# Layer A output projection: reordered seven-product (Winograd) schedule, with pre-split combined weights and pre-summed activations staged in DRAM

A Trainium2 kernel in Tile, reviewed for correctness before it was run.

## The reference

~~~python
import math
import jax, jax.numpy as jnp
from jax import lax
import numpy as np
D_MODEL = 1024
BATCH = 1
SEQ = 2048
DEPTH = 2
DEC_BATCH = 8
DEC_SEQ = 4
PAST_LEN = 16384
PAGE_SIZE = 128
N_MIXERS = 2
N_CHUNK_LAYERS = (DEPTH + 1) // 2
N_SSM_LAYERS = DEPTH // 2
CHUNK = 128
EXP_A = 2 * D_MODEL
N_GROUPS_A = 8
GROUP_DIM_A = EXP_A // N_GROUPS_A
EXP_B = D_MODEL
SSM_GROUP = 16
N_GROUPS_B = EXP_B // SSM_GROUP
STATE_P = 64
DT_MIN = 1e-3
DT_MAX = 1e-1
EPS = 1e-6
kernel_name = "hybrid_chunk_gmlp_s5_decode_step"
def rmsnorm(x, g):
    xf = x.astype(jnp.float32)
    y = xf * lax.rsqrt(jnp.mean(xf * xf, axis=-1, keepdims=True) + EPS)
    return (y * g.astype(jnp.float32)).astype(x.dtype)
def layernorm(x, g, b):
    xf = x.astype(jnp.float32)
    mu = jnp.mean(xf, axis=-1, keepdims=True)
    xc = xf - mu
    y = xc * lax.rsqrt(jnp.mean(xc * xc, axis=-1, keepdims=True) + EPS)
    return (y * g.astype(jnp.float32) + b.astype(jnp.float32)).astype(x.dtype)
def chunk_gmlp(h, w_in, ln_g, ln_b, w_s, b_s, w_out):
    bn, seq_len, _ = h.shape
    u, v, z = jnp.split(h @ w_in, 3, axis=-1)
    v = layernorm(v, ln_g, ln_b)
    c = min(seq_len, CHUNK)
    n_chunks = seq_len // c
    mask = jnp.tril(jnp.ones((c, c), dtype=bool))
    ws = jnp.where(mask, w_s[:, :c, :c], 0)
    vc = v.reshape(bn, n_chunks, c, N_GROUPS_A, GROUP_DIM_A)
    s = jnp.einsum('hts,bnshd->bnthd', ws, vc) + jnp.transpose(b_s[:, :c])[None, None, :, :, None]
    gated = u * s.reshape(bn, seq_len, EXP_A) * jax.nn.silu(z)
    return gated @ w_out, v
def zoh(a_re, a_im, log_dt, b_re, b_im):
    dt = jnp.exp(log_dt.astype(jnp.float32))[:, None]
    ar = a_re.astype(jnp.float32)
    ai = a_im.astype(jnp.float32)
    mag = jnp.exp(dt * ar)
    ang = dt * ai
    abar_re = mag * jnp.cos(ang)
    abar_im = mag * jnp.sin(ang)
    nr = abar_re - 1.0
    ni = abar_im
    den = ar * ar + ai * ai
    coef_re = (nr * ar + ni * ai) / den
    coef_im = (ni * ar - nr * ai) / den
    br = b_re.astype(jnp.float32)
    bi = b_im.astype(jnp.float32)
    bbar_re = coef_re[..., None] * br - coef_im[..., None] * bi
    bbar_im = coef_re[..., None] * bi + coef_im[..., None] * br
    return abar_re, abar_im, bbar_re, bbar_im
def _combine(e1, e2):
    a1r, a1i, b1r, b1i = e1
    a2r, a2i, b2r, b2i = e2
    return (a2r * a1r - a2i * a1i,
            a2r * a1i + a2i * a1r,
            a2r * b1r - a2i * b1i + b2r,
            a2r * b1i + a2i * b1r + b2i)
def s5_mixer(h, h0_re, h0_im, w_in, a_re, a_im, log_dt, b_re, b_im, c_re, c_im, d_skip,
             w_glu1, b_glu1, w_glu2, b_glu2, w_out):
    bn, seq_len, _ = h.shape
    xb, z = jnp.split(h @ w_in, 2, axis=-1)
    xg = xb.astype(jnp.float32).reshape(bn, seq_len, N_GROUPS_B, SSM_GROUP)
    abr, abi, bbr, bbi = zoh(a_re, a_im, log_dt, b_re, b_im)
    bu_re = jnp.einsum('blgk,gpk->blgp', xg, bbr)
    bu_im = jnp.einsum('blgk,gpk->blgp', xg, bbi)
    ar = jnp.broadcast_to(abr, bu_re.shape)
    ai = jnp.broadcast_to(abi, bu_re.shape)
    acr, aci, hr, hi = lax.associative_scan(_combine, (ar, ai, bu_re, bu_im), axis=1)
    if h0_re is not None:
        h0r = h0_re.astype(jnp.float32)[:, None]
        h0i = h0_im.astype(jnp.float32)[:, None]
        hr = hr + acr * h0r - aci * h0i
        hi = hi + acr * h0i + aci * h0r
    cr = c_re.astype(jnp.float32)
    ci = c_im.astype(jnp.float32)
    y = jnp.einsum('gkp,blgp->blgk', cr, hr) - jnp.einsum('gkp,blgp->blgk', ci, hi)
    y = y.reshape(bn, seq_len, EXP_B) + d_skip.astype(jnp.float32) * xb.astype(jnp.float32)
    y = jax.nn.gelu(y).astype(h.dtype)
    y = (y @ w_glu1 + b_glu1) * jax.nn.sigmoid(y @ w_glu2 + b_glu2)
    out = (y * jax.nn.silu(z)) @ w_out
    return out, hr[:, -1], hi[:, -1]
def _trunk(x, h0_re, h0_im, norm_pre, norm_post,
           w_in_a, ln_v_g, ln_v_b, w_s, b_s, w_out_a,
           w_in_b, a_re, a_im, log_dt, b_re, b_im, c_re, c_im, d_skip,
           w_glu1, b_glu1, w_glu2, b_glu2, w_out_b):
    v_rows, st_re, st_im = [], [], []
    for i in range(DEPTH):
        j = i // N_MIXERS
        hn = rmsnorm(x, norm_pre[i])
        if i % N_MIXERS == 0:
            out, v = chunk_gmlp(hn, w_in_a[j], ln_v_g[j], ln_v_b[j], w_s[j], b_s[j], w_out_a[j])
            v_rows.append(v)
        else:
            h0r = None if h0_re is None else h0_re[j]
            h0i = None if h0_im is None else h0_im[j]
            out, hr, hi = s5_mixer(hn, h0r, h0i, w_in_b[j], a_re[j], a_im[j], log_dt[j],
                                   b_re[j], b_im[j], c_re[j], c_im[j], d_skip[j],
                                   w_glu1[j], b_glu1[j], w_glu2[j], b_glu2[j], w_out_b[j])
            st_re.append(hr)
            st_im.append(hi)
        x = x + rmsnorm(out, norm_post[i])
    return x, jnp.stack(v_rows), jnp.stack(st_re), jnp.stack(st_im)
def setup_inputs(seed: int = 0) -> dict:
    key = jax.random.key(seed)
    ks = jax.random.split(key, 28)
    f32 = jnp.float32
    nrm = lambda k, s, sc: jax.random.normal(k, s, f32) * sc
    na, nb = N_CHUNK_LAYERS, N_SSM_LAYERS
    n_idx = jnp.arange(STATE_P, dtype=f32)
    return {
        "x_prompt": nrm(ks[0], (BATCH, SEQ, D_MODEL), 1.0),
        "x_sample": nrm(ks[1], (DEC_BATCH, DEC_SEQ, D_MODEL), 1.0),
        "state_ssm_re": nrm(ks[2], (nb, DEC_BATCH, N_GROUPS_B, STATE_P), 0.3),
        "state_ssm_im": nrm(ks[3], (nb, DEC_BATCH, N_GROUPS_B, STATE_P), 0.3),
        "norm_pre": 1.0 + nrm(ks[4], (DEPTH, D_MODEL), 0.02),
        "norm_post": 1.0 + nrm(ks[5], (DEPTH, D_MODEL), 0.02),
        "w_in_a": nrm(ks[6], (na, D_MODEL, 3 * EXP_A), D_MODEL ** -0.5),
        "ln_v_g": 1.0 + nrm(ks[7], (na, EXP_A), 0.02),
        "ln_v_b": nrm(ks[8], (na, EXP_A), 0.01),
        "w_s": nrm(ks[9], (na, N_GROUPS_A, CHUNK, CHUNK), CHUNK ** -0.5),
        "b_s": 1.0 + nrm(ks[10], (na, N_GROUPS_A, CHUNK), 0.1),
        "w_out_a": nrm(ks[11], (na, EXP_A, D_MODEL), EXP_A ** -0.5),
        "w_in_b": nrm(ks[12], (nb, D_MODEL, 2 * EXP_B), D_MODEL ** -0.5),
        "a_re": -0.5 + nrm(ks[13], (nb, N_GROUPS_B, STATE_P), 0.01),
        "a_im": jnp.pi * n_idx + nrm(ks[14], (nb, N_GROUPS_B, STATE_P), 0.01),
        "log_dt": jax.random.uniform(ks[15], (nb, N_GROUPS_B), f32, math.log(DT_MIN), math.log(DT_MAX)),
        "b_re": nrm(ks[16], (nb, N_GROUPS_B, STATE_P, SSM_GROUP), (2 * SSM_GROUP) ** -0.5),
        "b_im": nrm(ks[17], (nb, N_GROUPS_B, STATE_P, SSM_GROUP), (2 * SSM_GROUP) ** -0.5),
        "c_re": nrm(ks[18], (nb, N_GROUPS_B, SSM_GROUP, STATE_P), (2 * STATE_P) ** -0.5),
        "c_im": nrm(ks[19], (nb, N_GROUPS_B, SSM_GROUP, STATE_P), (2 * STATE_P) ** -0.5),
        "d_skip": nrm(ks[20], (nb, EXP_B), 1.0),
        "w_glu1": nrm(ks[21], (nb, EXP_B, EXP_B), EXP_B ** -0.5),
        "b_glu1": nrm(ks[22], (nb, EXP_B), 0.01),
        "w_glu2": nrm(ks[23], (nb, EXP_B, EXP_B), EXP_B ** -0.5),
        "b_glu2": nrm(ks[24], (nb, EXP_B), 0.01),
        "w_out_b": nrm(ks[25], (nb, EXP_B, D_MODEL), EXP_B ** -0.5),
    }
def reference(x_prompt, x_sample, state_ssm_re, state_ssm_im, norm_pre, norm_post,
              w_in_a, ln_v_g, ln_v_b, w_s, b_s, w_out_a,
              w_in_b, a_re, a_im, log_dt, b_re, b_im, c_re, c_im, d_skip,
              w_glu1, b_glu1, w_glu2, b_glu2, w_out_b):
    y_prompt, _, ssm_re_prompt, ssm_im_prompt = _trunk(
        x_prompt, None, None, norm_pre, norm_post,
        w_in_a, ln_v_g, ln_v_b, w_s, b_s, w_out_a,
        w_in_b, a_re, a_im, log_dt, b_re, b_im, c_re, c_im, d_skip,
        w_glu1, b_glu1, w_glu2, b_glu2, w_out_b)
    y_sample, chunk_v_sample, ssm_re_sample, ssm_im_sample = _trunk(
        x_sample, state_ssm_re, state_ssm_im, norm_pre, norm_post,
        w_in_a, ln_v_g, ln_v_b, w_s, b_s, w_out_a,
        w_in_b, a_re, a_im, log_dt, b_re, b_im, c_re, c_im, d_skip,
        w_glu1, b_glu1, w_glu2, b_glu2, w_out_b)
    return (y_prompt, y_sample, chunk_v_sample, ssm_re_prompt, ssm_im_prompt, ssm_re_sample, ssm_im_sample)
_drawn_inputs = setup_inputs
def setup_inputs(seed=0):
    import zlib
    import numpy as np
    out = dict(_drawn_inputs(seed))
    spreads = {}
    factors = {'ln_v_g': 8.027, 'ln_v_b': 16.198, 'a_re': 14.847, 'b_glu1': 6.123, 'b_glu2': 21.65}
    for name, (base, spread) in spreads.items():
        noise = np.random.default_rng([zlib.crc32(name.encode()), seed]).standard_normal(out[name].shape)
        drawn = base * np.exp(spread * noise) if base else spread * noise
        out[name] = __import__('jax').numpy.asarray(drawn.astype(out[name].dtype))
    for name, factor in factors.items():
        out[name] = (out[name] * factor).astype(out[name].dtype)
    return out
~~~

## The kernel before

This version passed the check below.

Parts that the change does not touch are left out, as marked.

~~~python
from contextlib import ExitStack, contextmanager
import numpy as np
import concourse.bass as bass
import concourse.tile as tile
from concourse import mybir
F32 = mybir.dt.float32
F32R = mybir.dt.float32r
I32 = mybir.dt.int32
AF = mybir.ActivationFunctionType
ALU = mybir.AluOpType
PSUM = bass.MemoryType.PSUM
MUL, ADD, SUB = ALU.mult, ALU.add, ALU.subtract
D = 1024
EXP = 2048
NB = 4
TB = 512
NS = 32
TX = TB + NS
AL = 512
TXP = 640
L = 16
NC_ = 128
G = 64
K16 = 16
CW = NC_ + 8
J = L // 2
KO = (0, 4, 1, 5, 2, 6, 3, 7)
EPS = 1e-6
class Trunk:
# ... lines 30 to 34 left out
    def pool(self, name, bufs=1, **kw):
        return self.tc.tile_pool(name=name, bufs=bufs, reuse_waits="tile", **kw)
# ... lines 37 to 41 left out
    def bank(self):
        return self.ps.tile([128, 512], F32, tag="mm", name="mm", bufs=8 - self.na)
    def aux(self):
        return self.ps.tile([128, 512], F32, tag="aux", name="aux", bufs=self.na)
    def mm(self, out, lhsT, rhs, start, stop):
        self.nc.tensor.matmul(out, lhsT, rhs, start=start, stop=stop)
    def mm3(self, out, a, b, first, last):
        self.mm(out, a[0], b[0], first, False)
        self.mm(out, a[0], b[1], False, False)
        self.mm(out, a[1], b[0], False, last)
    def split(self, hi, lo, src, e=None):
        self.nc.scalar.copy(hi, src)
        return (e or self.nc.vector).tensor_tensor(lo, src, hi.bitcast(F32), SUB)
    def weight(self, src, shape):
# ... lines 56 to 62 left out
        st = self.wst.tile([128, n], F32, tag="wst", name="wst")
# ... lines 64 to 66 left out
        hi = pool.tile([128, n], F32R, tag="whi", name="whi", align_bytes=AL)
        lo = pool.tile([128, n], F32R, tag="wlo", name="wlo", align_bytes=AL)
        self.lastv = self.split(hi, lo, st)
        return hi.rearrange(pat, **kw), lo.rearrange(pat, **kw)
    def behind(self):
        return self.tc.issue_after(self.lastv.ins)
    def later(self, out, src):
        with self.tc.issue_after(self.last.ins):
            self.nc.sync.dma_start(out, src)
    def rsqrt(self, out, a, P, n):
        nc = self.nc
        y = out.bitcast(I32)
        t = self.sm.tile([128, 4], F32, tag="nt", name="nt")[:P, :n]
# ... lines 80 to 85 left out
    def rstd(self, ms, P, n):
        rs = self.sm.tile([128, 4], F32, tag="rs", name="rs")[:P, :n]
# ... lines 88 to 90 left out
    def prep_load(self, srcs, P):
        xs = []
        for src in srcs:
            x = self.xp.tile([128, D], F32, tag="x", name="x")[:P]
# ... lines 95 to 97 left out
    def prep(self, xs, P, gbc, hn, col, stk=None):
        nc = self.nc
        n = len(xs)
        ss = self.sm.tile([128, 2, 4], F32, tag="ss", name="ss")[:P, :, :n]
        ms = self.sm.tile([128, 4], F32, tag="ms", name="ms")[:P, :n]
        for i, x in enumerate(xs):
            for h in range(2):
                j = self.xp.tile([128, 512], mybir.dt.bfloat16, tag="junk", name="junk", bufs=1)[:P]
# ... lines 106 to 109 left out
        for i, x in enumerate(xs):
            nc.vector.scalar_tensor_tensor(x, x, rs[:, i:i + 1], gbc[:P], MUL, MUL)
            c = slice(col + i * P, col + i * P + P)
            for h in range(2):
# ... lines 114 to 123 left out
                if stk is not None:
                    for e in range(2):
                        nc.gpsimd.tensor_copy(stk[:, k4, e * P:(e + 1) * P], hn[:, e, k4, c])
    def evac(self, o, h, bk, st):
        self.nc.scalar.copy(o[:, h * 512:h * 512 + 512], bk)
        self.nc.vector.bn_stats(st[:, h], bk)
    def post(self, os, sts, P, gbc, res, dst, fast=False):
        nc = self.nc
        n = len(os)
        mv = self.sm.tile([128, 4, 2], F32, tag="mv", name="mv")[:P, :n]
        ms = self.sm.tile([128, 4], F32, tag="ms", name="ms")[:P, :n]
        xs = []
        for i in range(n):
            x = self.xp.tile([128, D], F32, tag="x", name="xr")[:P]
# ... lines 138 to 148 left out
    def consts(self):
        nc, I = self.nc, self.I
        c = self.cst
        self.ident = c.tile([128, 128], F32, name="ident")
        nc.sync.dma_start(self.ident, I["ident"])
    def consts_a(self, c, tmp):
        nc, I = self.nc, self.I
        self.one = c.tile([128, 128], F32, name="one")
# ... lines 157 to 162 left out
    def load_gpre(self, c, i):
        g = c.tile([128, D], F32, tag="gpre", name="gpre")
        self.nc.sync.dma_start(g, self.I["gpre"][i:i + 1, :].to_broadcast([128, D]))
        return g
    def load_gpost(self, c, i):
        g = c.tile([128, D], F32, tag="gpost", name="gpost")
        self.later(g, self.I["gpost"][i:i + 1, :].to_broadcast([128, D]))
        return g
    def consts_a2(self, c, tmp):
        nc, I = self.nc, self.I
        self.gpost = self.load_gpost(c, 0)
        self.lng = c.tile([128, 16], F32, name="lng")
        self.lnb = c.tile([128, 16], F32, name="lnb")
# ... lines 176 to 178 left out
        for nm, P in (("p", 128), ("s", NS)):
            raw = tmp.tile([128, 8, 128], F32, tag="x", name="wsraw")[:P, :, :P]
            nc.sync.dma_start(raw, I["ws" + nm])
            mk = tmp.tile([128, 8, 128], I32, tag="x", name="mk")[:P, 0, :P]
            nc.sync.dma_start(mk, I["mask" + nm])
            ws = c.tile([128, 8, P], F32, name="ws" + nm)
# ... lines 185 to 187 left out
            bs = tmp.tile([128, 8, 128], F32, tag="x", name="bsbc")[:, :, :P]
            nc.sync.dma_start(bs, I["bs" + nm].rearrange("(o h) t -> o h t", o=1).to_broadcast([128, 8, P]))
            R = c.tile([128, 16, P], F32, name="R" + nm)
# ... lines 191 to 200 left out
        (self.wsp, self.Rp), (self.wss, self.Rs) = out
    def mm_sample(self, out, st, w, first, last):
        self.mm(out, st, w[0], first, False)
        self.mm(out, st, w[1], False, last)
# ... lines 205 to 208 left out
    def v_phase(self, b, hn, hook=None, uhook=None):
# ... lines 210 to 212 left out
        st = self.sm.tile([128, 4, 4, 6], F32, tag="vst", name="vst")
        if smp:
            self.vs = self.smp.tile([128, EXP], F32, name="vs")
            nc.gpsimd.memset(self.vs, 0.0)
            sts = self.smp.tile([NS, 4, 6], F32, name="vsts")
        for n in range(4):
# ... lines 219 to 232 left out
            vq = self.vg.tile([128, 4, 512], F32, tag="vg", name="vq", align_bytes=AL)
            for i in range(4):
                nc.scalar.copy(vq[:, i], bk[i])
                nc.vector.bn_stats(st[:, i, n], bk[i])
            self.vq.append(vq)
            if hook:
# ... lines 239 to 243 left out
        if smp:
            mvs = self.smp.tile([NS, 2], F32, name="mvs")
            rss = self.smp.tile([NS, 1], F32, name="rss")
            nc.vector.bn_aggr(mvs, sts)
            nc.vector.tensor_scalar(mvs[:, 1:2], mvs[:, 1:2], EPS, None, ADD)
            self.rsqrt(rss, mvs[:, 1:2], NS, 1)
            nc.vector.tensor_scalar(self.vs[:NS], self.vs[:NS], mvs[:, 0:1], rss, SUB, MUL)
        mv = self.sm.tile([128, 4, 2], F32, tag="vmv", name="vmv")
        ve = self.sm.tile([128, 4], F32, tag="vve", name="vve")
        rs = self.sm.tile([128, 4], F32, tag="vrs", name="vrs")
        for i in range(4):
            nc.vector.bn_aggr(mv[:, i], st[:, i])
        nc.vector.tensor_scalar(ve, mv[:, :, 1], EPS, None, ADD)
        self.rsqrt(rs, ve, 128, 4)
        self.vst = (mv, rs)
        self.norm_v(0)
    def cv_out(self, h):
        nc, I = self.nc, self.I
        c = slice(h * D, h * D + D)
        cv = self.xp.tile([128, D], F32, tag="x", name="cv")[:NS]
        for op, r in ((MUL, "lngr"), (ADD, "lnbr")):
            gb = self.xp.tile([128, D], F32, tag="x", name="gb")[:NS]
# ... lines 266 to 268 left out
    def norm_v(self, n):
        mv, rs = self.vst
        for i in range(4):
            v = self.vq[n][:, i]
            self.nc.vector.tensor_scalar(v, v, mv[:, i, 0:1], rs[:, i:i + 1], SUB, MUL)
    def cols(self, b):
        return [(0, TB)] if b < NB - 1 else [(0, 256), (256, TX - 256)]
    def fmajor(self, w, hn, cols, ks=range(8)):
        bk = [self.bank() for _ in cols]
# ... lines 278 to 282 left out
    def spill(self, b, q):
        with self.tc.issue_after(self.last.ins):
            self.nc.sync.dma_start(self.gat[b // 2][4 * q:4 * q + 4].rearrange("k p x -> p k x"),
                                   self.gq[q][:, :, :TB])
    def uz_phase(self, b, hn, hook=None):
        nc, I = self.nc, self.I
        smp = b == NB - 1
        cols = self.cols(b)
        self.gq = []
        for db in range(16):
            if hook:
                hook(db)
            if b % 2 == 0 and db in (6, 10, 14):
                self.spill(b, (db - 6) // 4)
            if db % 4 == 0:
                self.gq.append(self.vg.tile([128, 4, TX], F32, tag="vg", name="gq", align_bytes=AL))
            gt = self.gq[-1][:, db % 4]
            wu = self.weight(I["wuz"][db, :, 0], (8, 128))
            u = self.fmajor(wu, hn, cols)
            wz = self.weight(I["wuz"][db, :, 1], (8, 128))
            z = self.fmajor(wz, hn, cols)
            a = self.tmp.tile([128, TX], F32, tag="a", name="a")
# ... lines 305 to 307 left out
            vq = self.vq[db // 4]
            if db % 4 == 1 and db < 12:
                self.norm_v(db // 4 + 1)
            if smp and db in (2, 4):
                self.cv_out(db // 2 - 1)
            d0 = (db % 4) * 128
            s = self.bank()
            for i in range(4):
                self.mm(s[:, i * 128:i * 128 + 128], vq[:, i, d0:d0 + 128], self.wsp[:, db // 2], True, True)
            s3 = s.rearrange("p (i t) -> p i t", i=4)
            g3 = gt[:, 0:TB].rearrange("p (i t) -> p i t", i=4)
            R = self.Rp[:, db:db + 1, :].to_broadcast([128, 4, 128])
            nc.vector.scalar_tensor_tensor(g3, s3, self.lng[:, db:db + 1], R, MUL, ADD)
            n = TB
            if smp:
                s2 = self.bank()[:, :NS]
                self.mm(s2, self.vs[:, db * 128:db * 128 + 128], self.wss[:, db // 2], True, True)
                nc.vector.scalar_tensor_tensor(gt[:, TB:TX], s2, self.lng[:, db:db + 1], self.Rs[:, db], MUL, ADD)
                n = TX
            nc.vector.tensor_tensor(gt[:, :n], gt[:, :n], a[:, :n], MUL)
            if b == 0 and db > 3:
                self.cpow(db - 4)
            elif b == 1:
# ... lines 331 to 334 left out
            elif b == 2:
                if db == 0:
                    tb2 = self.tc.tile_pool(name="tb2", bufs=2, reuse_waits="tile")
# ... lines 338 to 340 left out
                if db == 15:
                    tb2.__exit__(None, None, None)
    def tmajor(self, nk, src, smp, wsrc, emit, last=False, hook=None):
        for h in range(2):
            bk = [self.bank() for _ in range(4 + smp)]
            inner = last and h == 1
            ws = []
            for kp in range(nk // 2):
                if hook:
                    hook(h * (nk // 2) + kp)
                w = self.weight(wsrc[h, kp], (2, 512))
                ws += [(w[0][:, kk], w[1][:, kk]) for kk in range(2)]
                if not inner:
                    for k in (2 * kp, 2 * kp + 1):
                        s, ss = src(k)
                        f, l = k == 0, k == nk - 1
                        for i in range(4):
                            c = slice(i * 128, i * 128 + 128)
                            self.mm3(bk[i], (s[:, 0, c], s[:, 1, c]), ws[k], f, l)
                        if smp:
                            self.mm_sample(bk[4][:64, :], ss, ws[k], f, l)
            if inner:
                if smp:
                    for k in range(nk):
                        self.mm_sample(bk[4][:64, :], src(k)[1], ws[k], k == 0, k == nk - 1)
                    emit(h, bk[4], 4)
                for i in range(4):
                    c = slice(i * 128, i * 128 + 128)
                    for k in range(nk):
                        s = src(k)[0]
                        self.mm3(bk[i], (s[:, 0, c], s[:, 1, c]), ws[k], k == 0, k == nk - 1)
                    emit(h, bk[i], i)
            else:
                for i in range(4 + smp):
                    emit(h, bk[i], i)
    def combine_w(self):
        v, w = self.nc.vector, self.I["woa"]
        held = None
        for s in range(9):
            nxt = None
            if s < 8:
                kp, c = s // 2, slice((s % 2) * 512, (s % 2) * 512 + 512)
                t = self.vg.tile([128, 4, 512], F32, tag="vg", name="tw", align_bytes=AL)
                for i, (h, k) in enumerate(((0, kp), (1, kp), (1, kp + 4), (0, kp + 4))):
                    self.later(t[:, i], w[h, k][:, c])
                nxt = t, kp, c
            if held:
                t, kp, c = held
                b11, b12, b22, b21 = (t[:, i] for i in range(4))
                with self.behind():
                    v.tensor_tensor(b11, b12, b11, SUB)
                    v.tensor_tensor(b12, b22, b12, SUB)
                    v.tensor_tensor(b22, b22, b11, SUB)
                    v.tensor_tensor(b21, b22, b21, SUB)
                self.nc.gpsimd.dma_start(self.wtd[:, kp].rearrange("i p x -> p i x")[:, :, c], t)
            held = nxt
            yield
    def out_pair(self, s, hook):
        nc, I = self.nc, self.I
        v, e = nc.vector, nc.gpsimd
        smp = s == 1
        oc = self.oc = self.tc.tile_pool(name="oc", bufs=2, reuse_waits="tile")
        p = oc.__enter__()
        top = [self.vg.tile([128, 2, D], F32, tag="vg", name="oq", align_bytes=AL) for _ in range(2)]
        bot = [p.tile([128, 2, D], F32, tag="oq", name="oq") for _ in range(2)]
        T, B = ([o[i // 2][:, i % 2] for i in range(4)] for o in (top, bot))
        if smp:
            os_ = self.xp.tile([128, D], F32, tag="x", name="os")[:NS]
        sts = self.sm.tile([128, 4, 4, 6], F32, tag="vst", name="ost").rearrange("p i (h n) x -> p (i h) n x", h=2)
        sts = [sts[:, i] for i in range(8)]
        if smp:
            sts.append(self.sm.tile([128, 2, 6], F32, tag="ost4", name="ost"))
        c0, c1 = slice(0, 512), slice(512, 1024)
        gq = self.gq
        g = lambda k, c=slice(0, TB): gq[k // 4][:, k % 4, c]
        sc = slice(TB, TX)
        def even(k):
            t = p.tile([128, 512], F32, tag="ge", name="ge", bufs=4)
            self.later(t, self.gat[s][k])
            return t
        def s2(k):
            t = even(k)
            e.tensor_tensor(t, g(k), t, SUB)
            v.tensor_tensor(t, t, g(k + 8), ADD)
            return t
        def s3(k):
            t = even(k)
            e.tensor_tensor(t, t, g(k), SUB)
            return t
        def s1(k):
            e.tensor_tensor(g(k), g(k), g(k + 8), ADD)
            return g(k)
        def s4(k):
            t, u = even(k), even(k + 8)
            e.tensor_tensor(t, t, u, ADD)
            v.tensor_tensor(t, t, g(k), SUB)
            return t
        def ssum(k):
            t = self.tmp.tile([128, TX], F32, tag="a", name="a")[:, :NS]
            v.tensor_tensor(t, g(k, sc), g(k + 8, sc), ADD)
            return t
        def fold(b):
            t = self.tmp.tile([128, TX], F32, tag="a", name="a")[:NS, :512]
            self.fold_sample(t, b)
            return t
        def out(i, pr, bk):
            st = lambda r, h, x: v.bn_stats(sts[4 * r + i][:, h], x)
            t0, t1, b0, b1 = T[i][:, c0], T[i][:, c1], B[i][:, c0], B[i][:, c1]
            if pr == 1:
                nc.scalar.copy(t0, bk)
            elif pr == 6:
                v.tensor_tensor(t1, bk, t0, ADD)
            elif pr == 2:
                v.tensor_tensor(t0, bk, t0, ADD)
                st(0, 0, t0)
            elif pr == 7:
                v.tensor_tensor(b1, bk, t1, ADD)
                v.tensor_tensor(b0, b1, b0, SUB)
                st(1, 0, b0)
            elif pr == 5:
                v.tensor_tensor(b1, bk, b1, ADD)
                v.tensor_tensor(t1, bk, t1, ADD)
                st(1, 1, b1)
            elif pr == 3:
                v.tensor_tensor(t1, bk, t1, ADD)
                st(0, 1, t1)
            else:
                nc.scalar.copy(b0, bk)
        def out_s(pr, b):
            if pr == 1:
                self.fold_sample(os_[:, c0], b)
            elif pr == 2:
                v.tensor_tensor(os_[:, c0], os_[:, c0], fold(b), ADD)
                v.bn_stats(sts[8][:NS, 0], os_[:, c0])
            elif pr == 7:
                self.fold_sample(os_[:, c1], b)
            else:
                v.tensor_tensor(os_[:, c1], fold(b), os_[:, c1], SUB)
                v.bn_stats(sts[8][:NS, 1], os_[:, c1])
        low = lambda kp: I["woa"][0, kp]
        wt = lambda i: lambda kp: self.wtd[i, kp]
        plan = ((4, lambda k: g(k + 8), wt(3), None),
                (1, even, low, lambda k: g(k, sc)),
                (6, s2, wt(2), None),
                (7, s3, wt(1), lambda k: g(k, sc)),
                (5, s1, wt(0), None),
                (3, s4, lambda kp: I["woa"][1, kp + 4], ssum),
                (2, lambda k: even(k + 8), lambda kp: I["woa"][0, kp + 4], lambda k: g(k + 8, sc)))
        def rows(r, i0, i1, os):
            b = 2 * s + r
# ... lines 491 to 497 left out
        for n, (pr, a, wsrc, asmp) in enumerate(plan):
# ... lines 499 to 501 left out
            for kp in range(4):
                hook(n * 4 + kp)
                if smp and n == 6:
                    with self.behind():
                        next(fl)
                w = self.weight(wsrc(kp), (2, 512))
                wk = [(w[0][:, kk], w[1][:, kk]) for kk in range(2)]
                ks = (2 * kp, 2 * kp + 1)
                ts = []
                for k in ks:
                    x = a(k)
                    t = self.gs.tile([128, 2, TB], F32R, tag="gs", name="gs", align_bytes=AL)
                    self.split(t[:, 0], t[:, 1], x)
                    ts.append(t)
                    if asmp:
                        y = asmp(k)
                        u = p.tile([128, 2 * NS], F32R, tag="gss", name="gss", align_bytes=256)
                        self.split(u[:, :NS], u[:, NS:], y)
                        self.mm_sample(bs[:64, :], u, wk[k % 2], k == 0, k == 7)
                if asmp and kp == 3:
                    out_s(pr, bs)
                def mm(i, k):
                    c, t = slice(i * 128, i * 128 + 128), ts[k % 2]
                    self.mm3(bk[i], (t[:, 0, c], t[:, 1, c]), wk[k % 2], k == 0, k == 7)
                if kp < 3:
                    for k in ks:
                        for i in range(4):
                            mm(i, k)
                else:
                    for i in range(4):
                        for k in ks:
                            mm(i, k)
                        out(i, pr, bk[i])
        def fin():
            if smp:
                yield from self.post([os_], [sts[8][:NS]], NS, self.gpost, [I["xs"]], [self.x1s])
            yield from rows(0, 0, 4, T)
            if not smp:
                yield from fl
        return fin()
    def prep_jobs(self, b, src, srcs, gbc, pool, tag, step=2, w=None):
        hn = pool.tile([128, 2, 8, w or (TX if b == NB - 1 else TB)], F32R, tag=tag, name="hn",
                       align_bytes=AL if pool is self.hnp else 256)
        jobs = [(lambda i=i: self.prep_load([src[i + e] for e in range(step)], 128),
                 lambda xs, i=i: self.prep(xs, 128, gbc, hn, i * 128)) for i in range(0, 4, step)]
        if b == NB - 1:
            jobs.append((lambda: self.prep_load([srcs], NS), lambda xs: self.prep(xs, NS, gbc, hn, TB)))
        return hn, jobs
    def prep_held(self, b, hn):
        I, held = self.I, []
        jobs = []
        if b == NB - 1:
            jobs.append((lambda: self.prep_load([I["xs"]], NS), lambda xs: self.prep(xs, NS, self.gpre, hn, TB)))
        def rest(xs):
            self.prep(xs, 128, self.gpre, None, 0)
# ... lines 557 to 575 left out
    def layer_a(self):
        I = self.I
        with ExitStack() as s:
            ca = s.enter_context(self.pool("ca"))
            self.vg = s.enter_context(self.pool("vg", 6))
            self.xp = s.enter_context(self.pool("xp", 4))
            self.gs = s.enter_context(self.pool("gs", 3))
            self.tmp = s.enter_context(self.pool("tmp", 2))
            xs0 = self.prep_load([I["xp"][0, 0]], 128)
# ... lines 585 to 587 left out
            for i, (load, rest) in enumerate(jobs):
                if i < 2:
                    self.pre.append(self.weight(I["wv"][0, i], (2, 512)))
                rest(load() if i else xs0)
            self.pin = True
            fin = None
            def vhook(n):
                if b == 2:
                    for _ in range((3, 3, 2, 0)[n]):
                        with self.behind():
                            next(fin)
                if b % 2 and n == 0:
                    self.spill(b - 1, 3)
                if b == 0 and n == 1:
                    with self.tc.issue_after(self.last.ins):
                        self.consts_a2(ca, self.xp)
                if b == 0 and n == 2:
                    with self.tc.issue_after(self.last.ins):
                        self.tables_zoh()
            for b in range(NB):
                if b % 2:
                    self.unhold(hn, held)
                    if b == 3:
                        smp = self.tc.tile_pool(name="smp", bufs=1, reuse_waits="tile")
                        self.smp = smp.__enter__()
                        self.stk = self.smp.tile([128, 8, 2 * NS], F32R, name="stk", align_bytes=AL)
                        for e in range(2):
                            self.nc.gpsimd.tensor_copy(self.stk[:, :, e * NS:e * NS + NS], hn[:, e, :, TB:TX])
                cw = self.combine_w() if b == 1 else None
                self.v_phase(b, hn, vhook, (lambda i: i % 2 == 0 and next(cw)) if cw else None)
                if cw:
                    next(cw)
                if b == 1:
                    self.tables_e()
                if b == 2:
                    self.oc.__exit__(None, None, None)
                if b % 2 == 0:
                    held, jobs = self.prep_held(b + 1, hn)
                    gen = self.steps(jobs)
                    self.uz_phase(b, hn, lambda db: next(gen, None) if db in (8, 10, 12, 13) else None)
                    continue
                self.uz_phase(b, hn)
                if b == 1:
                    self.tb.__exit__(None, None, None)
                    hn, jobs = self.prep_jobs(2, I["xp"][2], None, self.gpre, self.hnp, "hn", 2, TX)
                else:
                    smp.__exit__(None, None, None)
                    g1 = self.load_gpre(ca, 1)
                    hn, jobs = self.prep_jobs(0, self.x1c(0), None, g1, self.hnp, "hn")
                gen = self.steps(jobs)
                fin = self.out_pair(b // 2, lambda i: next(gen, None) if i in (2, 8, 14) else None)
            with self.tc.high_priority(offset=-200):
                for _ in fin:
                    pass
            self.oc.__exit__(None, None, None)
            self.hn1 = [hn]
    def zoh(self, pool, P, lay, nsq):
        nc, I = self.nc, self.I
        v = nc.vector
        ta = pool.tile([128, 16, 64], F32, tag="x", name="zta")[:P]
        tb = pool.tile([128, 16, 64], F32, tag="x", name="ztb")[:P]
        T = [ta[:, i] for i in range(16)] + [tb[:, i] for i in range(16)]
        ar, ai, dt, x, k, r, p, e, s, c, z, den, ki, od, sg, t = T[:16]
        ms = T[16]
        nc.sync.dma_start(ar, I["are" + lay])
        nc.sync.dma_start(ai, I["aim" + lay])
        nc.sync.dma_start(dt, I["ldt" + lay])
        kii, odi, sgi = ki.bitcast(I32), od.bitcast(I32), sg.bitcast(I32)
        RND = 12582912.0
# ... lines 657 to 730 left out
    def tables_zoh(self):
        nc, I = self.nc, self.I
        v = nc.vector
        self.tb = self.tc.tile_pool(name="tb", bufs=1, reuse_waits="tile")
        pool = self.tb.__enter__()
        self.tbp = pool
        self.dT = pool.tile([16, 64], F32, name="dT")
        nc.sync.dma_start(self.dT, I["dT"])
        self.U = U = pool.tile([128, J + 1, 64], F32, name="tbU")
        self.W = W = pool.tile([128, J + 1, 64], F32, name="tbW")
# ... lines 741 to 744 left out
        for n, (ar, ai) in zip((1, 2, 4, 8), sq):
            m = min(n, J + 1 - n)
            sc = self.xp.tile([128, 16, 64], F32, tag="x", name="tsc")[:, :m]
# ... lines 748 to 757 left out
        t = self.xp.tile([128, 16, 64], F32, tag="x", name="tsc")
# ... lines 759 to 764 left out
        for i, nm in enumerate(("brs", "bis")):
            b = self.xp.tile([128, 64, 16], F32, tag="x", name="tbb")
# ... lines 767 to 772 left out
    def tables_e(self):
        nc, v, e = self.nc, self.nc.vector, self.nc.gpsimd
        sq, (Fr, Fi), p = self.zoh(self.xp, 64, "g", 2)
        E = [self.xp.tile([128, 16, 64], F32, tag="x", name="tE")[:64, :J] for _ in range(2)]
        v.tensor_copy(E[0][:, J - 1], Fr)
        v.tensor_copy(E[1][:, J - 1], Fi)
        sct = self.xp.tile([128, 16, 64], F32, tag="x", name="tsc")[:64, :8]
# ... lines 780 to 787 left out
    def cpow(self, c):
# ... lines 789 to 792 left out
        if c % 4 == 0:
            self.cc = []
            for nm in ("crs", "cis"):
                t = tp.tile([128, 8, 16], F32, tag=nm, name=nm, bufs=2)
                self.later(t, I[nm][:, g0:g0 + 8])
                self.cc.append(t)
            bs = tp.tile([128, 8, 16], F32, tag="bs", name="bs", bufs=2)
            nc.gpsimd.dma_start(bs, self.bsd[:, g0:g0 + 8])
            self.bs = tp.tile([128, 8, 48], F32R, tag="bsh", name="bsh", bufs=2)
# ... lines 802 to 804 left out
        o = tp.tile([128, 2, J + 1, 16], F32, tag="co", name="co", bufs=2)
        t = tp.tile([128, 2, J + 1, 16], F32, tag="ct", name="ct")
# ... lines 807 to 815 left out
        if c % 2 == 0:
            self.vt = tp.tile([16, 4, 2 * J - 1, 16], F32, tag="vt", name="vt")
            e.memset(self.vt[:, :, 0:7, :], 0.0)
        oh = tp.tile([128, 2, 2, J * 16], F32R, tag="oh", name="oh", bufs=2)
# ... lines 820 to 838 left out
    def bpow(self, p, fb):
        nc, I = self.nc, self.I
        q = []
        for nm in ("bqr", "bqi"):
            t = p.tile([128, 512], F32, tag=nm, name=nm)
# ... lines 844 to 846 left out
        er = p.tile([128, 512], F32, tag="er", name="er")
        ei = p.tile([128, 512], F32, tag="ei", name="ei")
# ... lines 849 to 851 left out
        o = p.tile([128, 8, 128], F32, tag="bo", name="bo", bufs=2)
        t = self.gs.tile([128, 512], F32, tag="gs", name="bt", align_bytes=AL)
# ... lines 854 to 857 left out
    def layer_b(self, s0):
        with ExitStack() as sr:
            zp = s0.enter_context(self.pool("zp", 2))
            with ExitStack() as s1:
                hb3 = self.yq = s0.enter_context(self.pool("hb3"))
                with ExitStack() as s2:
                    hb2 = s2.enter_context(self.pool("hb2"))
                    with ExitStack() as s3:
# ... lines 866 to 888 left out
                        S = self.hnp.tile([128, 32, 2, CW + 1], F32, tag="hn", name="S",
                                          align_bytes=AL).rearrange("p g r c -> p r g c")
                        self.nc.vector.memset(S[:, :, :, 0], 0.0)
                        with ExitStack() as s4:
# ... lines 893 to 901 left out
                            t1 = sp.tile([128, 2, 2, 4, 64], F32, tag="adv", name="sc", bufs=1)[:, :, :, 0, 0:32]
# ... lines 903 to 926 left out
    def xb_step(self, xf, fb, blocks):
# ... lines 928 to 931 left out
        X = xf.tile([128, 16, ln], F32, tag="X", name="Xf")
# ... lines 933 to 944 left out
    def z_phase(self, zp, blocks, fbs=range(8)):
        nc, I = self.nc, self.I
        for fb in fbs:
            w = self.weight(I["wib"][8 + fb], (8, 128))
            for b in blocks:
                cols = self.cols(b)
                z = zp.tile([128, 16, 32], F32, tag="z", name="z")
                bk = self.fmajor(w, self.hn1[b], cols)
                for (c0, n), o in zip(cols, bk):
                    r = self.relay(z, o, c0, n)
                    if r is not None:
                        zs = zp.tile([128, NS], F32, tag="zs", name="zs", bufs=1)
# ... lines 957 to 963 left out
    def state_in(self, sp, S, u):
        nc = self.nc
        G = sp.tile([128, 2, 4, NC_], F32, tag="G", name="G")
        gl, g0 = 4 * u, (u % 2) * 4
        for gh in range(2):
            fb = u // 2 + 4 * gh
            X = sp.tile([128, 4, 2, CW], F32, tag="X", name="Xi")
            self.load_x(X, fb, g0, 4)
            B = sp.tile([128, 4, 128], F32, tag="B", name="Bi")
# ... lines 973 to 991 left out
    def advance(self, pool, S, gl, n, src, dst):
        v = self.nc.vector
        g, m = slice(gl, gl + 4), NC_ // (2 * n)
        t = pool.tile([128, 2, 2, 4, 64], F32, tag="adv", name="adv", bufs=1)[:, :, :, :, :m]
# ... lines 996 to 1001 left out
    def scan(self, S, t):
        v = self.nc.vector
        t1, t2 = t[:, 0], t[:, 1]
        D = self.dc[3]
# ... lines 1006 to 1010 left out
    def s5_out(self, fp, opa, opb, S):
        nc, I = self.nc, self.I
        stt = nc.vector.scalar_tensor_tensor
        h0 = fp.tile([128, 64, 8], F32, name="h0")
        nc.sync.dma_start(h0, I["h0k"])
        for u in range(16):
# ... lines 1017 to 1019 left out
            T = opa.tile([128, 4, 128], F32, tag="T", name="T", bufs=3)
            nc.sync.dma_start(T, self.td[fb][:, gu:gu + 4])
            X = opa.tile([128, 4, 2, CW], F32, tag="X", name="Xo", bufs=4)
            self.load_x(X, fb, gu, 4)
            Co = opa.tile([128, 4, 128], F32, tag="Co", name="Co")
            nc.sync.dma_start(Co, self.cod[fb].rearrange("p g t k -> p g (t k)")[:, gu:gu + 4])
            if gh == 0:
                G = opa.tile([128, 2, 4, NC_], F32, tag="G", name="Go")
# ... lines 1028 to 1035 left out
            H = opb.tile([128, 4, CW + NC_], F32, tag="H", name="H")
# ... lines 1037 to 1042 left out
            Y = opb.tile([128, 4, CW + NC_], F32, tag="Y", name="Y")
# ... lines 1044 to 1055 left out
    def finals(self, fp, opb, S):
        nc, I = self.nc, self.I
        v = nc.vector
        h0 = fp.tile([128, 2, 32, 8], F32, tag="f", name="h0s")
        nc.sync.dma_start(h0, I["h0s"])
        G = S[:, :, :, NC_ + 1:CW + 1]
        t = opb.tile([128, 2, 2, 4, 64], F32, tag="adv", name="ht", bufs=1)[:, 0, 0].rearrange("p g c -> p (g c)")
        t = t.rearrange("p (g b) -> p g b", b=8)
        hs = fp.tile([128, 2, 32, 8], F32, name="hs")
# ... lines 1065 to 1069 left out
        hp = fp.tile([128, 2, 32], F32, name="hp")
# ... lines 1071 to 1073 left out
        o = fp.tile([128, 512], F32, tag="f", name="hpo")[:64, :128]
# ... lines 1075 to 1080 left out
        o = fp.tile([128, 512], F32, tag="f", name="hso")
        v.tensor_copy(o, b)
        nc.gpsimd.dma_start(self.O["ss"].rearrange("i p n -> p i n"), o.rearrange("p (i n) -> p i n", i=4))
    def layer_c(self):
        nc, I = self.nc, self.I
        with ExitStack() as s:
# ... lines 1087 to 1093 left out
            for nm in ("bg1", "bg2"):
                t = cc.tile([128, 8], F32, name=nm)
# ... lines 1096 to 1103 left out
    def y_tile(self, q):
        return self.yq.tile([128, 2, 8, TX if q == 3 else TB], F32R, tag="hb3", name="y", align_bytes=256)
    def y_part(self, pool, y, q, k):
        nc = self.nc
        n = TX if q == 3 else TB
        t = pool.tile([128, TX if q else TB], F32, tag="y", name="yst", bufs=2 if q else 1)
# ... lines 1110 to 1120 left out
    def glu(self, q, y):
# ... lines 1122 to 1125 left out
        m = self.mp.tile([128, 2, 8, TXP], F32R, tag="m", name="m", align_bytes=AL)
        if q == 0:
            self.gpost = None
        stk = self.mp.tile([128, 8, 2 * NS], F32R, name="stk2", align_bytes=AL) if smp else None
        for fb in range(8):
# ... lines 1131 to 1136 left out
            zt = self.gt.tile([128, TX], F32, tag="z", name="zt")
# ... lines 1138 to 1141 left out
            a = self.gt.tile([128, TX], F32, tag="a", name="ga")
# ... lines 1143 to 1146 left out
            sz = self.gt.tile([128, TX], F32, tag="s", name="gs")
# ... lines 1148 to 1159 left out
    def out_b(self, q, m, stk):
        nc, I = self.nc, self.I
        smp = q == 3
        o = [self.op2.tile([128, D], F32, tag="o", name="o") for _ in range(4)]
        if smp:
            os_ = self.op2.tile([128, D], F32, tag="o", name="os")[:NS]
        sts = [self.sm.tile([128, 2, 6], F32, tag=f"ost{i}", name="ost") for i in range(4 + smp)]
        yo = self.O["yp"].rearrange("(c j) d -> j c d", j=16)
        def src(k):
            return m[:, :, k], (stk[:, k] if smp else None)
        def emit(h, bk, i):
# ... lines 1171 to 1178 left out
            else:
                self.evac(o[i], h, bk, sts[i])
            if smp and h:
                if i == 4:
                    self.post1(os_, sts[4][:NS], NS, self.x1s, self.O["ys"], nc.vector)
                else:
                    self.post1(o[i], sts[i], 128, self.x1d[4 * q + i], yo[4 * q + i],
                               nc.vector)
        self.tmajor(8, src, smp, I["wob"], emit, smp)
        if not smp:
            j = 4 * q
# ... lines 1190 to 1192 left out
    def post1(self, og, st, P, res, dst, e):
        nc = self.nc
        v = nc.vector
        mv = self.sm.tile([128, 4, 2], F32, tag="mv", name="mv")[:P, 0]
        ms = self.sm.tile([128, 4], F32, tag="ms", name="ms")[:P, :1]
        x = self.xp.tile([128, D], F32, tag="x", name="xr")[:P]
        self.later(x, res)
        v.bn_aggr(mv, st)
        v.scalar_tensor_tensor(ms, mv[:, 0:1], mv[:, 0:1], mv[:, 1:2], MUL, ADD)
        rs = self.rstd(ms, P, 1)
        for h in range(2):
            c = slice(h * 512, h * 512 + 512)
            e.scalar_tensor_tensor(x[:, c], og[:, c], rs, x[:, c], MUL, ADD)
            (nc.scalar, nc.sync)[h].dma_start(dst[:, c], x[:, c])
    def build(self):
        tc = self.tc
        with self.ctx as s:
            dr = s.enter_context(tc.tile_pool(name="dr", bufs=1, space=bass.MemoryType.DRAM))
            self.dr = dr
            self.x1d = dr.tile([16, 128, D], F32, name="x1d")
            self.x1s = dr.tile([NS, D], F32, name="x1s")
# ... lines 1214 to 1216 left out
            self.d4, self.d8, *self.dc = (self.cst.tile([128, 2, 2, 32], F32, name=f"d{n}")
                                          for n in (4, 8, 16, 32, 64, 128))
            t = lambda n, shape: dr.tile(shape, F32, name=n)
            self.gat = [t(f"gat{i}", [16, 128, TB]) for i in range(2)]
            self.wtd = t("wtd", [4, 4, 128, 1024])
            self.bsd = t("bsd", [128, 64, 16])
            self.ed = [t(f"ed{i}", [J, 64, 64]) for i in range(2)]
            self.cod = [t(f"cod{i}", [128, 8, J, 16]) for i in range(8)]
            self.td = [t(f"td{i}", [128, 8, 128]) for i in range(8)]
            self.bind = [t(f"bind{i}", [128, 8, 128]) for i in range(8)]
            self.xd = [t(f"xd{i}", [16, 16, 8, CW]) for i in range(8)]
            self.zd = [t(f"zd{i}", [128, NB, 16, 32]) for i in range(8)]
            self.gd = [t(f"gd{i}", [128, 2, 4, NC_]) for i in range(8)]
            self.zsd = [t(f"zsd{i}", [128, NS]) for i in range(8)]
            self.yd = [t(f"yd{i}", [16, 16, 8, NC_]) for i in range(8)]
            self.ysd = [t(f"ysd{i}", [4, 16, 8, 8]) for i in range(8)]
            self.whs, self.wn = [s.enter_context(self.pool("whl", 3))] * 3, 0
            with ExitStack() as sb:
                with self.pool("hnp", 1, side="right") as self.hnp:
                    with self.psum(2):
                        self.layer_a()
                    with self.psum(4):
                        self.layer_b(sb)
                with self.psum(2):
                    self.layer_c()
def _layout(inp):
# ... lines 1243 to 1269 left out
    out["bg1"], out["bg2"] = col(a["b_glu1"][0]), col(a["b_glu2"][0])
    ws, bs = a["w_s"][0], a["b_s"][0]
    out["wsp"] = c(ws[:, perm][:, :, perm].transpose(2, 0, 1))
    out["bsp"] = c(bs[:, perm])
    out["wss"] = c(np.broadcast_to(ws[:, :4, :4].transpose(2, 0, 1)[:, None, :, :, None],
# ... lines 1275 to 1294 left out
_OUTS = {"yp": (2048, D), "ys": (NS, D), "cv": (NS, EXP), "sp": (64, 128), "ss": (4, 128, 128)}
def kernel(**inputs):
# ... lines 1297 to 1300 left out
    for n, v in _layout(inputs).items():
        arrays[f"in_{n}_dram"] = v
        I[n] = nc.dram_tensor(f"in_{n}_dram", v.shape, mybir.dt.from_np(v.dtype), kind="ExternalInput").ap()
    for n, shape in _OUTS.items():
        O[n] = nc.dram_tensor(f"out_{n}_dram", shape, F32, kind="ExternalOutput").ap()
# ... lines 1306 to 1316 left out
~~~

## The change

The change moves work out of `out_pair`. The sixteen combined weight pieces in `wtd` are split into high and low halves once during block 1 and stored in `wsd`, so four of the seven products load ready halves through `weight_ready`. The sums of the even block's two feature halves are stored in `gsd` while that block is still resident, so `s4` needs one load and one subtraction. Products 7 and 6 trade places so that `s3` can build S1 in place for products 6, 5 and 3, and the elementwise work leaves GpSimd for VectorE.

~~~diff
--- before.py
+++ after.py
@@ -283,8 +283,35 @@
     def spill(self, b, q):
         with self.tc.issue_after(self.last.ins):
             self.nc.sync.dma_start(self.gat[b // 2][4 * q:4 * q + 4].rearrange("k p x -> p k x"),
                                    self.gq[q][:, :, :TB])
+    def spill_sum(self, b, k):
+        t = self.gs.tile([128, 512], F32, tag="gs", name="gd", align_bytes=AL)
+        g = lambda k: self.gq[k // 4][:, k % 4, :TB]
+        with self.behind():
+            self.nc.vector.tensor_tensor(t, g(k), g(k + 8), ADD)
+        self.nc.gpsimd.dma_start(self.gsd[b // 2][k], t)
+    def presplit(self, u):
+        if u:
+            i, kp, hi, lo = self.held_w
+            with self.tc.issue_after(self.last.ins):
+                self.nc.sync.dma_start(self.wsd[i, kp, :, 0], hi.bitcast(F32))
+                self.nc.sync.dma_start(self.wsd[i, kp, :, 1], lo.bitcast(F32))
+            self.held_w = hi = lo = None
+        if u < 16:
+            i, kp = u // 4, u % 4
+            t, hi, lo = (self.gs.tile([128, 1024], d, tag="gs", name="ws", align_bytes=AL) for d in (F32, F32R, F32R))
+            self.later(t, self.wtd[i, kp])
+            self.split(hi, lo, t)
+            self.held_w = i, kp, hi, lo
+    def weight_ready(self, src):
+        pool = self.whs[self.wn % len(self.whs)]
+        self.wn += 1
+        hi = pool.tile([128, 1024], F32R, tag="whi", name="whi", align_bytes=AL)
+        lo = pool.tile([128, 1024], F32R, tag="wlo", name="wlo", align_bytes=AL)
+        self.nc.sync.dma_start(hi.bitcast(F32), src[:, 0])
+        self.last = self.nc.sync.dma_start(lo.bitcast(F32), src[:, 1])
+        return [x.rearrange("p (a b) -> p a b", a=2) for x in (hi, lo)]
     def uz_phase(self, b, hn, hook=None):
         nc, I = self.nc, self.I
         smp = b == NB - 1
         cols = self.cols(b)
@@ -293,8 +320,12 @@
             if hook:
                 hook(db)
             if b % 2 == 0 and db in (6, 10, 14):
                 self.spill(b, (db - 6) // 4)
+            if b % 2 == 0 and db > 8:
+                self.spill_sum(b, db - 9)
+            if b == 1:
+                self.presplit(db)
             if db % 4 == 0:
                 self.gq.append(self.vg.tile([128, 4, TX], F32, tag="vg", name="gq", align_bytes=AL))
             gt = self.gq[-1][:, db % 4]
             wu = self.weight(I["wuz"][db, :, 0], (8, 128))
@@ -396,9 +427,9 @@
             held = nxt
             yield
     def out_pair(self, s, hook):
         nc, I = self.nc, self.I
-        v, e = nc.vector, nc.gpsimd
+        v = nc.vector
         smp = s == 1
         oc = self.oc = self.tc.tile_pool(name="oc", bufs=2, reuse_waits="tile")
         p = oc.__enter__()
         top = [self.vg.tile([128, 2, D], F32, tag="vg", name="oq", align_bytes=AL) for _ in range(2)]
@@ -413,27 +444,23 @@
         c0, c1 = slice(0, 512), slice(512, 1024)
         gq = self.gq
         g = lambda k, c=slice(0, TB): gq[k // 4][:, k % 4, c]
         sc = slice(TB, TX)
-        def even(k):
+        def even(k, src=None):
             t = p.tile([128, 512], F32, tag="ge", name="ge", bufs=4)
-            self.later(t, self.gat[s][k])
+            self.later(t, (self.gat if src is None else src)[s][k])
+            return t
+        def s3(k):
+            t = even(k)
+            v.tensor_tensor(t, t, g(k), SUB)
+            v.tensor_tensor(g(k), g(k), g(k + 8), ADD)
             return t
         def s2(k):
             t = even(k)
-            e.tensor_tensor(t, g(k), t, SUB)
-            v.tensor_tensor(t, t, g(k + 8), ADD)
+            v.tensor_tensor(t, g(k), t, SUB)
             return t
-        def s3(k):
-            t = even(k)
-            e.tensor_tensor(t, t, g(k), SUB)
-            return t
-        def s1(k):
-            e.tensor_tensor(g(k), g(k), g(k + 8), ADD)
-            return g(k)
         def s4(k):
-            t, u = even(k), even(k + 8)
-            e.tensor_tensor(t, t, u, ADD)
+            t = even(k, self.gsd)
             v.tensor_tensor(t, t, g(k), SUB)
             return t
         def ssum(k):
             t = self.tmp.tile([128, TX], F32, tag="a", name="a")[:, :NS]
@@ -449,15 +476,16 @@
             if pr == 1:
                 nc.scalar.copy(t0, bk)
             elif pr == 6:
                 v.tensor_tensor(t1, bk, t0, ADD)
+                v.tensor_tensor(b1, bk, b1, ADD)
+                v.tensor_tensor(b0, b1, b0, SUB)
+                st(1, 0, b0)
             elif pr == 2:
                 v.tensor_tensor(t0, bk, t0, ADD)
                 st(0, 0, t0)
             elif pr == 7:
-                v.tensor_tensor(b1, bk, t1, ADD)
-                v.tensor_tensor(b0, b1, b0, SUB)
-                st(1, 0, b0)
+                v.tensor_tensor(b1, bk, t0, ADD)
             elif pr == 5:
                 v.tensor_tensor(b1, bk, b1, ADD)
                 v.tensor_tensor(t1, bk, t1, ADD)
                 st(1, 1, b1)
@@ -477,14 +505,14 @@
             else:
                 v.tensor_tensor(os_[:, c1], fold(b), os_[:, c1], SUB)
                 v.bn_stats(sts[8][:NS, 1], os_[:, c1])
         low = lambda kp: I["woa"][0, kp]
-        wt = lambda i: lambda kp: self.wtd[i, kp]
+        wt = lambda i: lambda kp: self.wsd[i, kp]
         plan = ((4, lambda k: g(k + 8), wt(3), None),
                 (1, even, low, lambda k: g(k, sc)),
+                (7, s3, wt(1), lambda k: g(k, sc)),
                 (6, s2, wt(2), None),
-                (7, s3, wt(1), lambda k: g(k, sc)),
-                (5, s1, wt(0), None),
+                (5, g, wt(0), None),
                 (3, s4, lambda kp: I["woa"][1, kp + 4], ssum),
                 (2, lambda k: even(k + 8), lambda kp: I["woa"][0, kp + 4], lambda k: g(k + 8, sc)))
         def rows(r, i0, i1, os):
             b = 2 * s + r
@@ -503,9 +531,9 @@
                 hook(n * 4 + kp)
                 if smp and n == 6:
                     with self.behind():
                         next(fl)
-                w = self.weight(wsrc(kp), (2, 512))
+                w = self.weight_ready(wsrc(kp)) if pr > 3 else self.weight(wsrc(kp), (2, 512))
                 wk = [(w[0][:, kk], w[1][:, kk]) for kk in range(2)]
                 ks = (2 * kp, 2 * kp + 1)
                 ts = []
                 for k in ks:
@@ -627,16 +655,17 @@
                     self.uz_phase(b, hn, lambda db: next(gen, None) if db in (8, 10, 12, 13) else None)
                     continue
                 self.uz_phase(b, hn)
                 if b == 1:
+                    self.presplit(16)
                     self.tb.__exit__(None, None, None)
                     hn, jobs = self.prep_jobs(2, I["xp"][2], None, self.gpre, self.hnp, "hn", 2, TX)
                 else:
                     smp.__exit__(None, None, None)
                     g1 = self.load_gpre(ca, 1)
                     hn, jobs = self.prep_jobs(0, self.x1c(0), None, g1, self.hnp, "hn")
                 gen = self.steps(jobs)
-                fin = self.out_pair(b // 2, lambda i: next(gen, None) if i in (2, 8, 14) else None)
+                fin = self.out_pair(b // 2, lambda i: next(gen, None) if i in (0, 3, 6) else None)
             with self.tc.high_priority(offset=-200):
                 for _ in fin:
                     pass
             self.oc.__exit__(None, None, None)
@@ -1218,8 +1247,10 @@
                                           for n in (4, 8, 16, 32, 64, 128))
             t = lambda n, shape: dr.tile(shape, F32, name=n)
             self.gat = [t(f"gat{i}", [16, 128, TB]) for i in range(2)]
             self.wtd = t("wtd", [4, 4, 128, 1024])
+            self.wsd = t("wsd", [4, 4, 128, 2, 1024])
+            self.gsd = [t(f"gsd{i}", [8, 128, TB]) for i in range(2)]
             self.bsd = t("bsd", [128, 64, 16])
             self.ed = [t(f"ed{i}", [J, 64, 64]) for i in range(2)]
             self.cod = [t(f"cod{i}", [128, 8, J, 16]) for i in range(8)]
             self.td = [t(f"td{i}", [128, 8, 128]) for i in range(8)]
~~~

## The check

The check is the build for the chip, then a run in the instruction-level simulator with its race detector on. The run must end, and the outputs must be finite and agree with the reference within bounds. The ways it can end:

A. it passes
B. a data race: two accesses to the same memory (SBUF, PSUM or DRAM) that nothing orders, a PSUM bank conflict among them
C. a semaphore race: a wait that different increments can meet, or an increment or clear that is not ordered with a wait and can change what the wait sees
D. deadlock or hang: instructions wait on each other for ever, whether the build finds the cycle, the simulator stops, or the run times out
E. NaN or inf turns up in an output or on the way
F. wrong values: finite, but they differ from the reference by more than the check allows
G. a read of memory that was never written or still holds another tile's data, or an access out of bounds
H. the build refuses the kernel: no space, an operand or instruction that the hardware rules do not allow, or a check of the builder such as low-precision accumulation
I. the chip stops the program with an error

## The review, before the run

**Algebra of the new order (safe).** Let A11 and A12 be the even block's halves, and A21 and A22 the resident `g(k)` and `g(k+8)`.
- `s3` forms A11−A21, then overwrites `g(k)` with S1 = A21+A22. Product 4 has already used `g(k+8)`, and nothing later needs plain A21 in columns 0 to TB.
- `s2` gives S1−A11, product 5 uses `g(k)` = S1, and `s4` gives (A11+A12)−S1. All match Winograd.
- In `out`, product 7 sets b1 = P7+P1. Product 6 sets t1 = P6+P1, completes b1 to U3, and makes b0 = U3−P4. Products 5, 3 and 2 finish the rest.
- Each `st` call follows its final value. The bottom rows are complete at n=4, before `next(fl)` at n=6.

**Sample columns (safe).** `s3` changes only `slice(0, TB)`, and the sample operands read `sc = slice(TB, TX)`. Product 7 still precedes product 3 in `out_s`.

**`wsd` coverage (safe).** `presplit(db)` runs for db 0..15 and loads piece u = 4i+kp. The store of piece u happens in call u+1, and `self.presplit(16)` stores the last. All 16 pieces exist before `out_pair(0)`, and `wtd` is finished by the ninth `next(cw)`, right after the preceding `v_phase`. Tile orders the DRAM store and load.

**`gs` slots (safe).** Bufs is 3 and each slot is 4096 bytes per partition. `presplit` takes exactly three tiles (`t`, `hi`, `lo`) and issues the stores of the old pair before new tiles are asked for. The `gd` tile is short-lived: one vector add, then one DMA. No wait cycle appears.

**`vg` slots (safe).** `spill_sum` keeps gq[0] and gq[1] in use longer. gq[2] and gq[3] take the slots of vq[0] and vq[1], which are last read at db 3 and db 7, so six slots are enough.

**Weight halves through DRAM (mostly safe).** Both directions use `bitcast(F32)`, so no DMA cast occurs on the sync queue and the rounded bits survive. A builder rule about who may produce an F32R matmul operand is the remaining risk. `weight_ready` sets `self.last` but not `lastv`. The `behind()` at n=6 still finds the vector instruction from product 3's `weight`.

**Prefetch timing (safe).** The `(0, 3, 6)` hook still advances the generator three times, and the earlier `x` tiles fit the four slots.

**`gsd` coverage (the place that deserves the least trust).** The tile is `[8, 128, TB]`. Its only writer is `spill_sum`, called only here:

`if b % 2 == 0 and db > 8: self.spill_sum(b, db - 9)`

The loop is `for db in range(16)`, so db runs 9..15 and k runs 0..6. The call comes at the head of the trip, before block db is computed, so k=7 needs g(15) and would belong to a seventeenth trip.

The existing `spill` has the same shape. Its calls at db 6, 10 and 14 cover q 0..2, and `vhook` finishes the job with `if b % 2 and n == 0: self.spill(b - 1, 3)`. No matching `spill_sum(b - 1, 7)` was added there. The hunk offsets (27, 31, 31, 27, 28, 28, 28, 29) account for every changed line, so no omitted line holds such a call.

The reader covers all eight. Product 3 runs kp 0..3 with `ks = (2 * kp, 2 * kp + 1)`, so at kp=3 `s4(7)` executes `even(k, self.gsd)` and loads `gsd[s][7]`. No write ever reaches those 128×512 values, for s=0 or s=1. No dependency edge exists, so Tile has nothing to wait for and the race detector sees no second access.

The load first happens in `out_pair(0)`, and the simulator holds NaN in that region. `t - g(7)` is NaN, so P3 is NaN for all 512 columns. It then enters t1, the `bn_stats` of the top rows, the post-norm and `yp`. Values cannot stay finite, so wrong finite output is unlikely. The doubt is only whether the report names the unwritten read or the NaN it yields.

Chances: A 3, B 2, C 1, D 3, E 34, F 3, G 47, H 6, I 1.

Forecast: G

## The result

The version produced NaN or inf.

~~~text
NonfiniteError: gsd0_78 has 65536 nan elements, 100%
~~~

## The repair

A later version passed the same check. Against the failing version:

~~~diff
--- before.py
+++ after.py
@@ -619,18 +619,19 @@
                 rest(load() if i else xs0)
             self.pin = True
             fin = None
             def vhook(n):
                 if b == 2:
                     for _ in range((3, 3, 2, 0)[n]):
                         with self.behind():
                             next(fin)
                 if b % 2 and n == 0:
+                    self.spill_sum(b - 1, 7)
                     self.spill(b - 1, 3)
                 if b == 0 and n == 1:
                     with self.tc.issue_after(self.last.ins):
                         self.consts_a2(ca, self.xp)
                 if b == 0 and n == 2:
                     with self.tc.issue_after(self.last.ins):
                         self.tables_zoh()
             for b in range(NB):
                 if b % 2:
~~~

## Why

**The fault.** `gsd` has eight entries along its first axis: `self.gsd = [t(f"gsd{i}", [8, 128, TB]) for i in range(2)]`. Its only writer is `spill_sum`, and the failing version calls that from a single place:

`if b % 2 == 0 and db > 8:`
`self.spill_sum(b, db - 9)`

The loop is `for db in range(16)`, so db takes 9 to 15 in this branch and k takes 0 to 6. That is seven stores for eight entries. The call stands at the head of the trip, before block db is computed, and `spill_sum(b, k)` needs `g(k + 8)`. Entry 7 needs block 15, which the last trip computes after that call, so its store has to come later than any head-of-trip call.

The reader takes all eight entries. Product 3 uses `s4`, and `for kp in range(4)` with `ks = (2 * kp, 2 * kp + 1)` makes k run 0 to 7. The last one executes `t = even(k, self.gsd)` with k=7 and loads `gsd[0][7]` in the first `out_pair`. Nothing has written those bytes, and Tile has no earlier access to order the load against. The simulator fills memory that was never written with NaN.

**The arithmetic of the message.** One entry is 128 × 512 = 65536 elements, which is the count in `gsd0_78 has 65536 nan elements, 100%`. The whole of `gsd0` is 8 × 65536 = 524288 elements, so the 100% must refer to the one entry read and not to the tile. This fits entries 0 to 6 being written and entry 7 being entirely unwritten.

**The repair.** It adds one line in `vhook`, `self.spill_sum(b - 1, 7)`, under the existing `if b % 2 and n == 0:`. The hook runs in the `v_phase` of the odd block. That is after the even block's `uz_phase`, so g(15) exists. It is before the odd block's `uz_phase` executes `self.gq = []`, so `self.gq` still holds the even block's tiles. `self.spill(b - 1, 3)` already used this place for the last quarter of `gat`.

The line serves b=1 and b=3, so it fills both `gsd[0][7]` and `gsd[1][7]`. It supplies the missing sum rather than hiding the NaN, so it is a cure. Every other line in the repair's diff is context. Since the repaired version passed, the new product order, the pre-split weights in `wsd` and the moves from GpSimd to VectorE were not at fault under this check.

**Not settled.** The message names a tile, not an instruction, and does not say whether it was raised at the DMA's read or later. The meaning of the suffix `_78` is not shown. That `gsd1` would have failed in the same way follows from the code; no message shown reports it.

## On a chip

Yes, it would do harm: the load would bring in whatever bytes the HBM held, a wrong eighth of product 3's contraction would be added into `t1` for the even block, and the post-norm and layer B would carry it into the outputs with no instruction objecting. This rests on the code; no page or run shown says what never-written HBM holds on a chip.

## The review in hindsight

The review named the cause and chose another letter. It counted the writer ("db runs 9..15 and k runs 0..6") against the reader (`s4(7)` loads `gsd[s][7]`). It saw that `spill` has a finishing call in `vhook` that `spill_sum` lacks, and used the hunk offsets to rule out an omitted line. That is the whole fault.

The letter went wrong at "The doubt is only whether the report names the unwritten read or the NaN it yields", after which G got 47 and E got 34. The review had already written that "the simulator holds NaN in that region". In this run the DRAM memory that was never written was simply filled with NaN. `gsd` is a separately named tile in the DRAM pool with no earlier holder shown for its bytes, so the unwritten load returns NaN, and the first thing to be reported is a non-finite value.

The review followed the NaN on through P3, the statistics and `yp`. The tool already named the staging tile `gsd0`, so the failure did not need to travel that far.

## What to carry to other kernels

When a change stages partial results in a new buffer, count the indices written over every trip and compare them with the indices the reader takes and with the buffer's declared size. A store at the head of a trip that needs the result of the trip before lags the work by one, so the last index needs a further call once the last trip's work is done. Where an older staging path beside it has such a finishing call, look for its twin. In this run the DRAM entry that nobody wrote was reported as NaN under the staging tile's name, and the element count matched the size of one entry; which entry it was had to come from the code.
